# A change to a kernel

A Trainium2 kernel in raw Bass for eight cores. Each change is traced through the code before it is run; then its result is given, and at the end why.

## The inputs

From the reference program:

~~~python
D_MODEL = 1024
BATCH = 4
SEQ = 4096
DEPTH = 1
HEAD_DIM = 64
HEADS_PER_GROUP = D_MODEL // 128
ATT_GROUPS = ((128, 1), (512, 4), (2048, 16))
N_ATT_GROUPS = len(ATT_GROUPS)
N_ATT_HEADS = N_ATT_GROUPS * HEADS_PER_GROUP
ATT_WIDTH = N_ATT_HEADS * HEAD_DIM
ATT_OUT_WIDTH = HEADS_PER_GROUP * HEAD_DIM
ROT_DIM = HEAD_DIM // 4
ROPE_THETA = 500000.0
Q_BLOCK = 128
POOL_WINDOWS = (2, 4, 8, 16)
POOL_GROUPS = len(POOL_WINDOWS)
POOL_GROUP_WIDTH = D_MODEL // 8
POOL_WIDTH = POOL_GROUPS * POOL_GROUP_WIDTH
IN_WIDTH = 3 * ATT_WIDTH + POOL_WIDTH + 2 * D_MODEL
D_FF = -(-8 * D_MODEL // (3 * 256)) * 256
NORM_EPS = 1e-6
kernel_name = "hybrid_dilated_attn_pool_gated_block"
def setup_inputs(seed: int = 0) -> dict:
    key = jax.random.key(seed)
    ks = jax.random.split(key, 16)
    f32 = jnp.float32
    def dense(k, shape, fan_in):
        return jax.random.normal(k, shape, f32) * (fan_in ** -0.5)
    def gain(k, shape):
        return jnp.ones(shape, f32) + 0.02 * jax.random.normal(k, shape, f32)
    return {
        "x": jax.random.normal(ks[0], (BATCH, SEQ, D_MODEL), f32),
        "norm_mix": gain(ks[1], (DEPTH, D_MODEL)),
        "w_in": dense(ks[2], (DEPTH, D_MODEL, IN_WIDTH), D_MODEL),
        "w_pool_group": dense(ks[3], (DEPTH, POOL_GROUPS, POOL_GROUP_WIDTH, POOL_GROUP_WIDTH), POOL_GROUP_WIDTH),
        "pool_scale": gain(ks[4], (DEPTH, POOL_WIDTH)),
        "w_att_branch": dense(ks[5], (DEPTH, ATT_OUT_WIDTH, D_MODEL), ATT_OUT_WIDTH),
        "w_pool_branch": dense(ks[6], (DEPTH, POOL_WIDTH, D_MODEL), POOL_WIDTH),
        "w_out": dense(ks[7], (DEPTH, D_MODEL, D_MODEL), D_MODEL),
        "norm_ffn": gain(ks[8], (DEPTH, D_MODEL)),
        "w_ffn_gate": dense(ks[9], (DEPTH, D_MODEL, D_FF), D_MODEL),
        "w_ffn_up": dense(ks[10], (DEPTH, D_MODEL, D_FF), D_MODEL),
        "w_ffn_down": dense(ks[11], (DEPTH, D_FF, D_MODEL), D_FF),
        "norm_final": gain(ks[12], (D_MODEL,)),
    }
~~~

## The kernel

This version passes the check below. Parts that the changes do not touch are left out, as marked.

~~~python
import numpy as np
import concourse.bass as bass
import concourse.mybir as mybir
from concourse.bass_utils import run_bass_kernel_spmd
from contextlib import ExitStack
from dataclasses import dataclass, field
F32 = mybir.dt.float32
BF16 = mybir.dt.bfloat16
ALU = mybir.AluOpType
AF = mybir.ActivationFunctionType
D = 1024
S = 4096
NT = 2048
DFF = 2816
NJ = 22
EPS = 1e-6
GROUPS = ((128, 1), (512, 4), (2048, 16))
NBLK = (17, 20, 32)
BASE = 16512
UT_H, UT_O, ATT = 0, 8192, 16384
CST, MSK, ONE = 20480, 20608, 21120
A0 = 21248
QK_OFF = (A0, A0 + 3744, A0 + 7968)
V_OFF = (A0 + 2112, A0 + 6048, A0 + 11040)
ACC = A0 + 14112
WP = A0 + 18208
PT = A0 + 21280
RP, RPS, RT1, RT2 = A0 + 22816, A0 + 23584, A0 + 24352, A0 + 24736
TABO = A0 + 25120
NTMP = A0 + 28864
WP2 = A0 + 29888
POOLT = (WP2, A0 + 2048, A0 + 1024, A0)
MERGED, HT4, HT5 = A0 + 3744, A0 + 11936, A0 + 18208
SIG, M12, RING = ACC, ACC + 2048, (TABO, TABO + 2208)
WO = (A0 + 3072, A0 + 24352, A0 + 26656, A0 + 28864, A0 + 29376, A0 + 30912, A0 + 31424, MSK)
ACTT, RS2 = 8192, 19456
FT, SQ2 = ACC, A0
WGU = (TABO, A0 + 3744, A0 + 5792)
WD = (A0 + 7840, A0 + 28192)
SIL = A0 + 10656
OST = (A0 + 27168, A0 + 27680, A0 + 2048, A0 + 2560)
LQK = (4224, 4608, 6144)
TOFF = (0, 2112, 4416)
PIECES = ((2048, 512), (2560, 512), (3072, 512), (3584, 512), (1536, 512), (1024, 512), (512, 512), (0, 512))
LAG, TURN = 15, 5
ADDS = dict(
    one=dict(one=1), vones=dict(vones=1),
    sqa=dict(sq_a=1), sqd=dict(sq_d=1), norm=dict(filled=1, root=2, u=8),
    qk=dict(filled=1, out_a=1), va=dict(filled=1, out_a=1), vd=dict(filled=1, out_d=1),
    gather=dict(rin=32, rps=80), turn=dict(rt=3), back=dict(rout=16, rope=32),
# ... lines 51 to 58 left out
EMPTIED = dict(norm=("root", 1), qk=("out_a", 0), va=("out_a", 0), vd=("out_d", 0), scores=("exp", 0), acc=("acc", 0),
               zhalo=("out_a", 0), z=("out_a", 0), poolmm=("out_a", 0), tanh=("out_a", 0), yp=("out_d", 0),
               light=("gm", 1), yA=("gm", 2), yP=("gm", 1), out=("ht", 0), root2=("root2", 1), down=("ht", 0),
               sil=("sil", 0), actt=("actt", 0))
@dataclass(eq=False)
class Item:
    kind: str
    u: int = 0
    m: int = 0
    c: int = 0
    k: int = 0
    n: int = 512
    part: str = ""
    banks: tuple = ()
    held: tuple = ()
    ref: object = None
    src: object = None
    after: object = None
    at: dict = field(default_factory=dict)
class Plan:
    def __init__(self):
        self.order, self.count = [], dict.fromkeys((s for a in ADDS.values() for s in a), 0)
        self.stood = [None] * 8
        self.nbank, self.nbanks = 0, 4
        self.steps = [(u, s) for u in range(12) for s in range(8)]
        self.ready = [None] * 12
        self.n_item, self.since, self.need, self.even = 0, 0, 1, None
        self.nstep = 0
        self.pend, self.norm_q, self.turns, self.to_gather = [], [], [], []
        self.due = False
        self.marks = {}
        self.ht_at, self.sqf_at, self.sqo_at, self.ft_at, self.fin_at = {}, [None] * 2, [None] * 2, [None] * 2, [None] * 2
        self.tanh_at, self.yp_at, self.branch_at, self.edge_at, self.root_at = {}, {}, {}, {}, [None] * 2
        self.front()
        self.units()
        self.merge_front()
        self.merge()
        self.project()
        self.ffn(0, self.norm_parts(2))
        self.down(0)
        self.ffn(1, self.norm_parts(0))
        self.down_last()
    def put(self, kind, banks=(), **kw):
        it = Item(kind, banks=tuple(banks), **kw)
        it.held = tuple(self.stood[b] for b in it.banks if self.stood[b] is not None)
        for sem, k in ADDS.get(kind, {}).items():
            self.count[sem] += k
        it.at = {**self.count, **self.marks}
        for b in it.banks:
            self.stood[b] = (kind, it)
        self.order.append(it)
        return it
    def emptied_by(self, it, kind, by):
        for b in it.banks:
            if self.stood[b] is not None and self.stood[b][1] is it:
                self.stood[b] = (kind, by)
    def take(self):
        b = 4 + self.nbank % self.nbanks
        self.nbank += 1
        return (b,)
    def tile(self, u, typ, m, part="own", src=None):
        return lambda: self.put("qk", self.take(), u=u, c=typ, m=m, part=part, src=self.source(src))
    def vtile(self, u, blocks, src=None, on_act=False):
        def emit():
            on_dve = u < 2 and not on_act
            it = self.put("vd" if on_dve else "va", self.take(), u=u, ref=blocks, src=self.source(src))
            self.marks["v_d" if on_dve else "v_a", u] = self.count["out_d" if on_dve else "out_a"]
            return it
        return emit
    def source(self, src):
        return self.normed[src] if isinstance(src, int) else src
    def halo(self, u, m=0, src=None):
        return self.tile(u, 1, m, "halo", src)
    def unit_items(self, u):
        items = [self.tile(u, typ, m) for typ in range(2) for m in range(4)]
        items += [self.halo(u, m) for m in range(4 if u % 3 == 2 else 1)]
        blocks = v_blocks(u % 3)
        return items + [self.vtile(u, blocks[b:b + 4]) for b in range(0, len(blocks), 4)], len(items)
    def pair_mode(self, on):
        self.nbanks, self.nbank = 2 if on else 4, 0
    def finish_due(self):
        if self.due and self.norm_q:
            self.put_div()
        self.due = False
    def put_div(self):
        sp, c = self.norm_q.pop(0)
        self.put("div", u=sp, c=c)
    def scores(self, u, s, k=0):
        it = self.put("scores", (0, 1) if k == 0 else (6, 7), u=u, m=s, k=k, c=self.nstep % 3)
        self.nstep += 1
        self.pend.append(it)
    def weighted(self):
        sc = self.pend.pop(0)
        s = sc.m
        self.put("wsum", () if s % 2 else (2, 3), u=sc.u, m=s, ref=sc)
        if s % 2:
            acc = self.put("acc", u=sc.u, m=s // 2)
            self.stood[2] = self.stood[3] = ("acc", acc)
            if sc.u % 3 == 2 and s == 7:
                self.norm_q += [(sc.u // 3, c) for c in range(4)]
    def do_step(self):
        self.finish_due()
        if self.nbanks == 2:
            while self.pend:
                self.weighted()
# ... lines 164 to 166 left out
        else:
            if len(self.pend) > 1:
                self.weighted()
            u, s = self.steps.pop(0)
            self.scores(u, s)
            self.since, self.need = 0, 1 + s % 2 if self.even is None else self.even
        self.due = True
    def turn(self):
        _, u, j = self.turns.pop(0)
        self.put("turn", u=u, m=j)
        if j == 3:
            self.put("back", u=u)
    def finish_turns(self):
        while self.turns:
            self.turn()
    def run(self, item, u_done=None):
        it = item()
        self.n_item += 1
        if u_done is not None:
            self.to_gather.append(u_done)
        if self.to_gather and not self.turns:
            v = self.to_gather.pop(0)
            self.put("gather", u=v)
            self.turns += [(self.n_item + TURN + j, v, j) for j in range(4)]
            self.ready[v] = self.n_item + (LAG if v else 13)
        if self.turns and self.turns[0][0] <= self.n_item:
            self.turn()
        self.since += 1
        if self.since == 2:
            self.finish_due()
        if self.since >= self.need and self.steps:
            r = self.ready[self.steps[0][0]]
            if r is not None and r <= self.n_item:
                if self.steps[0] == (0, 0):
                    self.pair_mode(True)
                self.do_step()
        return it
    def retire(self, u):
        while self.steps and self.steps[0][0] <= u:
            self.do_step()
        while self.pend and self.pend[0].u <= u:
            self.weighted()
    def squares(self, i, c0=0, c1=8, half=-1):
        out = []
        for c in range(c0, c1):
            on_dve = c % 2 if half >= 0 else c in (3, 7)
            out.append(self.put("sqd" if on_dve else "sqa", m=i, c=c, k=half))
        return out
    def norm(self, i, sq, half=-1):
        self.normed[i] = self.put("norm", self.take(), m=i, k=half, ref=sq, after=self.normed[i - 2] if i > 1 else None)
        if i == 5:
            self.marks["u5"] = self.count["u"]
        return self.normed[i]
    def front(self):
        self.normed = [None] * 8
        self.put("one")
        self.put("wp", u=0)
        self.put("vones", u=0)
        self.put("vones", u=1)
        for i in range(3):
            for k in range(2):
                self.put("x", m=i, k=k)
        self.put("wp", u=1)
        b0, b1, b2 = v_blocks(0), v_blocks(1), v_blocks(2)
        sq = {}
        def half_items(h, src):
            return [self.tile(0, typ, h, "half", src) for typ in range(2)] + [self.vtile(0, b0[2 * h:2 * h + 2], src)]
        def of(u, m):
            return [self.tile(u, 0, m, src=m), self.tile(u, 1, m, src=m),
                    self.vtile(u, b0[4 * m:4 * m + 4] if u == 0 else b1[m:16:4], m, u == 0)]
        def norm(i):
            self.norm(i, sq[i])
            if i < 5:
                for k in range(2):
                    self.put("x", m=i + 3, k=k)
            if i < 7:
                sq[i + 1] = self.squares(i + 1)
        self.put("table")
        h0 = self.norm(0, self.squares(0, half=0), 0)
        half1 = self.squares(0, half=1)
        a = half_items(0, h0)
        self.run(a[0])
        h1 = self.norm(0, half1, 1)
        for k in range(2):
            self.put("x", m=3, k=k)
        sq[1] = self.squares(1)
        for item in a[1:] + half_items(1, h1):
            self.run(item)
        norm(1)
        for item in of(1, 0):
            self.run(item)
        norm(2)
        self.put("wp", u=2)
        for item in of(0, 1) + of(1, 1):
            self.run(item)
        norm(3)
        self.put("tab", u=0)
        for item in of(0, 2) + of(1, 2):
            self.run(item)
        norm(4)
        self.put("msk")
        for item in of(0, 3) + of(1, 3):
            self.run(item)
        norm(5)
        self.put("tab", u=1)
        self.run(self.halo(0, 0, 4), 0)
        self.run(self.vtile(0, b0[16:17], 4))
        norm(6)
        norm(7)
        self.put("vones", u=2)
        self.run(self.halo(1, 0, 4), 1)
        self.run(self.vtile(1, b1[16:20], 4))
        self.put("wp", u=3)
        self.put("tab", u=2)
        far = [self.tile(2, typ, m) for typ in range(2) for m in range(4)]
        far += [self.halo(2, m, 7 - m) for m in (3, 2, 1, 0)]
        for k, item in enumerate(far):
            self.run(item, 2 if k == 11 else None)
            if k == 5:
                self.put("wp", u=4)
        for k in range(0, 32, 4):
            self.run(self.vtile(2, b2[k:k + 4]))
        self.put("wp", u=5)
    def units(self):
        for u in range(3, 11):
            self.retire(u - 3)
            items, nqk = self.unit_items(u)
            for k, item in enumerate(items):
                self.run(item, u if k == nqk - 1 else None)
            if u + 3 < 12:
                self.put("wp", u=u + 3)
            if u == 9:
                for gz in range(3):
                    self.put("zw", c=gz)
            if u == 10:
                self.put("zw", c=3)
                self.put("wpg")
    def pooled(self, z):
        while any(p.m == z.m for p in self.b1_pend):
            self.pool_mm()
        k = z.c + 2 + (2 if z.m == 0 else 0)
        self.count["pool"] += k
        p = self.put("pool", c=z.c, m=z.m, n=k, ref=z, after=self.pre_at.get(z.m))
        self.b1_pend.append(p)
        self.pooled_at[z.c, z.m] = p
    def pool_mm(self):
        p = self.b1_pend.pop(0)
        self.pre_at[p.m] = self.put("poolmm", self.take(), c=p.c, m=p.m, ref=p)
        self.marks["poolt"] = self.count["out_a"]
    def z_item(self, gz, tg):
        def emit():
            if len(self.b1_pend) > 2:
                self.pool_mm()
            it = self.put("z", self.take(), c=gz, m=tg, after=self.edge_at.get(gz))
            if tg < 3:
                self.edge_at[gz] = self.put("zedge", c=gz, m=tg, ref=it)
            self.late.append(it)
            return it
        return emit
    def tanh(self, g):
        self.tanh_at[g.m, g.k] = self.put("tanh", m=g.m, k=g.k, ref=g)
        self.emptied_by(g, "tanh", self.tanh_at[g.m, g.k])
    def gate_item(self, n, held=None):
        def emit():
            g = self.put("gate", self.take(), m=n // 2, k=n % 2)
            if held is None:
                self.tanh(g)
            else:
                held.append(g)
            return g
        return emit
    def yp_item(self, it, bank=None):
        def emit():
            self.yp_at[it] = self.put("yp", (bank,) if bank else self.take(), m=it)
        return emit
    def merge_front(self):
        self.retire(8)
        items, nqk = self.unit_items(11)
        for item in items[8:12] + items[16:20]:
            self.run(item)
        self.finish_turns()
        self.pair_mode(False)
        self.put("zhalo", self.take())
        self.late, self.b1_pend, self.pooled_at, self.pre_at = [], [], {}, {}
# ... lines 351 to 353 left out
        self.put("pb", c=0)
        own, vown = items[0:8], items[12:16]
        for item in own[0:4]:
            self.run(item)
        self.retire(9)
        z = [self.z_item(gz, tg) for gz in (3, 2, 1, 0) for tg in range(4)]
# ... lines 360 to 365 left out
        for k, item in enumerate(mix):
# ... lines 367 to 393 left out
        for it in range(4):
            self.yp_item(it)()
        self.put("pb", c=2)
    def gates(self, it):
        s = it % 2
        gs = [self.put("gate", (4 * s + k,), m=it, k=k) for k in range(2)]
        for g in gs:
            self.tanh(g)
    def branches(self, it):
        s = it % 2
        b = self.branch_at[it] = self.put("branches", (4 * s + 2, 4 * s + 3), m=it)
        self.stood[4 * s + 2], self.stood[4 * s + 3] = ("yA", b), ("yP", b)
# ... lines 406 to 409 left out
        for item in g[8:10]:
            item()
        for it in range(32):
# ... lines 413 to 448 left out
    def sumsq(self, c, m, n, k, end=7):
        self.put("sumsq", c=c, m=m, n=n, k=k, ref=self.ht_at[c, m], after=self.sqf_at[c % 2] if c else None)
        if c:
            add = self.sqf_at[c % 2] = self.put("addsq", c=c, m=m, n=n, k=k, part="end" if c == end else "",
                                                after=self.sqo_at[k])
            if c == end:
                self.summed_at = add
# ... lines 456 to 477 left out
    def mean(self, k, bank):
        self.stat_at = self.sqo_at[k] = self.put("mean", (bank,), k=k, src=self.summed_at)
    def root2(self, k):
        m = self.stat[k] if self.stat else self.stat_at
        self.root_at[k] = self.put("root2", k=k, ref=m, after=self.ft_at[k])
        self.emptied_by(m, "root2", self.root_at[k])
    def put_ft(self, m, c):
        self.ft_at[m % 2] = self.put("ft", m=m, c=c, ref=self.root_at[m % 2])
    stat = None
    def norm_parts(self, tg0):
        self.stat = [None, None]
        def squares(tg, c):
            for x_ in (c, c + 1):
                self.sumsq(x_, tg0 + tg, 512, tg)
        def sums(tg):
            self.mean(tg, 4 + tg)
            self.stat[tg] = self.stat_at
        return [x_ for tg in range(2) for x_ in [lambda tg=tg, c=c: squares(tg, c) for c in range(0, 8, 2)]
                + [lambda tg=tg: sums(tg)]]
# ... lines 497 to 524 left out
    def down_last(self):
# ... lines 526 to 534 left out
        def fin():
            dc, t0, n, r = fin_q.pop(0)
            self.fin_at[r.k] = self.put("fin", c=dc, m=t0, n=n, ref=r, k=fk[0])
            fk[0] += 1
        def roots(pi, t0, n):
            m = self.sqo_at[0] = self.put("mean2", (pi % 2,), k=pi, n=n, src=self.summed_at)
            r = self.put("root2", k=pi % 2, n=n, ref=m, src=self.fin_at[pi % 2])
            self.emptied_by(m, "root2", r)
            if pi < 3:
                fin_q.extend((dc, t0, n, r) for dc in range(8))
            return r
        n_, due = 2, None
        for pi, (t0, n) in enumerate(((1024, 512), (1536, 256), (1792, 128), (1920, 128))):
            for dc in range(8):
# ... lines 549 to 556 left out
                if dc == 1 and due:
                    roots(*due)
                for _ in range(min(2 if pi in (0, 3) else 1, len(fin_q))):
                    fin()
            due = (pi, t0, n)
# ... lines 562 to 567 left out
    def __init__(self, eng):
        self.eng, self.met = eng, {}
    def wait_ge(self, sem, value):
        if value > self.met.get(id(sem), 0):
            self.met[id(sem)] = value
            self.eng.wait_ge(sem, value)
def held_value(held):
    kind, it = held
    sem, early = EMPTIED[kind]
    return sem, it.at[sem] - early
class Memory:
    def __init__(self, nc, es):
        self.nc, self.es, self.nview = nc, es, 0
        def dram(name, shape, dt=F32, kind="ExternalInput"):
            return nc.dram_tensor(name, list(shape), dt, kind=kind).ap()
        self.x, self.w_in = dram("x", [128, 8 * 4096]), dram("w_in", [128, 8 * 7168])
        self.tab, self.cst, self.msk = dram("tab", [128, 7488]), dram("cst", [128, 128]), dram("msk", [128, 1024])
        self.wpg, self.wab, self.wpb = dram("wpg", [128, 512]), dram("wab", [128, 4 * D]), dram("wpb", [128, 4 * D])
        self.wout, self.wgu, self.wd = dram("wout", [128, 8 * D]), dram("wgu", [128, 16 * DFF]), dram("wd", [128, 8 * DFF])
        self.oT = dram("oT", [D, NT], kind="ExternalOutput")
        self.rin, self.rout = (dram(n, [2, 32 * 6144], BF16, "Internal") for n in ("rin", "rout"))
        ps_s = es.enter_context(nc.psum_tensor("ps_s", [128, 1024], F32))
        ps_o = es.enter_context(nc.psum_tensor("ps_o", [128, 1024], F32))
        ps_p = es.enter_context(nc.psum_tensor("ps_p", [128, 2048], F32))
        self.ps_score = (ps_s[:, :], ps_p[:, 1024:2048])
        self.ps_o = ps_o[:, :]
        self.bank = [p[:, 512 * i:512 * i + 512] for p, n in ((ps_s, 2), (ps_o, 2), (ps_p, 4)) for i in range(n)]
        f32, bf = self.f32, self.bf
        self.uth, self.uto = (bf(n, o, 16384).rearrange("p (c t) -> p c t", c=8) for n, o in (("uth", UT_H), ("uto", UT_O)))
        self.att = bf("att", ATT, 8192).rearrange("p (c t) -> p c t", c=4)
        self.cstv, self.mskv, self.onev, self.tabv = f32("cst_s", CST, 128), bf("msk_s", MSK, 1024), bf("one_s", ONE, 128), \
            bf("tab_s", TABO, 7488)
        self.wpv = [bf("wp", o, 3072).rearrange("p (c n) -> p c n", c=8) for o in (WP, WP + 1536, WP2)]
        xbuf = [f32("xs", o, 4096) for o in (ATT, ACC, QK_OFF[2])]
        self.piece = [xbuf[i].rearrange("p (c t) -> p c t", c=8) for i in (0, 1, 2, 0, 1, 2, 0, 1)]
        self.half = [xbuf[0][:, 2048 * h:2048 * h + 2048].rearrange("p (c t) -> p c t", c=8) for h in range(2)]
        self.rsv = [f32("rs", NTMP + 512 * j, 512) for j in range(2)]
        self.qk = [bf("qk", QK_OFF[g], LQK[g]) for g in range(3)]
        self.vs = [bf("v", V_OFF[g], NBLK[g] * 192).rearrange("p (b k) -> p b k", k=192) for g in range(3)]
        self.acc2 = f32("acc", ACC, 4096).rearrange("p (e t) -> p e t", e=2)
        self.pts = [bf("pt", PT + 512 * i, 1024) for i in range(3)]
        self.rp, self.rps, self.rt1, self.rt2 = bf("rp", RP, 1536), bf("rps", RPS, 1536), f32("rt", RT1, 384), f32("rt", RT2, 384)
        self.ntm = [f32("ntm", NTMP + 512 * i, 512) for i in range(2)]
        self.zw = [bf("zw", WP + 512 * gz, 1024).rearrange("p (c n) -> p c n", c=8) for gz in range(4)]
        self.wpgv = bf("wpgs", WP + 2048, 512)
        self.zbuf = [[f32("zbuf", (2 * i + k) * 528, 528) for k in range(2)] for i in range(4)]
        self.tab2 = [f32("ta", 4224 + 528 * i, 528) for i in range(2)]
        self.t16 = f32("t16", 5280, 16)
        self.pre = [bf("pre", 5296 + i * 256, 512) for i in range(4)]
        self.poolt = [bf("poolt", o, 2048) for o in POOLT]
# ... lines 618 to 641 left out
    def f32(self, name, off, n):
        return self._at(name, off, n, F32)
    def bf(self, name, off, n):
        return self._at(name, off, n, BF16)
    def _at(self, name, off, n, dt):
        self.nview += 1
        return self.nc.alloc_sbuf_tensor_at(f"{name}_{self.nview}", [128, n], dt, offset=BASE + 4 * off)[:, :]
    def semaphores(self, names):
        for n in names:
            self.sem[n] = self.es.enter_context(self.nc.semaphore(n))
    def u_of(self, i, half=-1):
        t0, n = PIECES[i]
        if half >= 0:
            t0, n = t0 + 256 * half, 256
        return self.uth[:, :, t0:t0 + n] if t0 < 2048 else self.uto[:, :, t0 - 2048:t0 - 2048 + n]
    def x_of(self, i, half=-1):
        return self.piece[i] if half < 0 else self.half[half]
DMA_SEMS = ["cst"] + [f"x{i}" for i in range(8)] + [f"x{i}b" for i in range(8)] + ["msk", "wpg", "rin", "rps", "rout", "rope", "zw", "htin"] + \
    [f"{n}{i}" for n in ("wp", "tab", "wgu", "wd") for i in range(3)] + ["wgua0", "wgua1"] + \
    [f"{n}{i}" for n in ("gg", "ab", "pb") for i in range(2)] + [f"wo{i}" for i in range(8)] + [f"wdl{i}" for i in range(4)] + \
    [f"st{i}" for i in range(10)] + ["sth0", "sth1"]
def x_landed(i, c=0, half=-1):
    if i == 0:
        return "x0b" if half == 1 else "x0"
    return f"x{i}b" if c >= 4 else f"x{i}"
def tile_of(w, o, c, n):
    return w[:, o:o + c * n].rearrange("p (c n) -> p c n", c=c)
def v_blocks(g):
    d = GROUPS[g][1]
    own = [(b, "own", b // (16 // d) + 128 * d * (b % (16 // d))) for b in range(16)]
    return own + [(16 + r, "halo", 2048 - 128 * d + r) for r in range(d)]
def step_blocks(g, s):
    if g == 1:
        r, q0 = s // 2, 2 * (s % 2)
        return [(4 * r + q, 4 * r + q - 1 if q else 16 + r) for q in (q0, q0 + 1)]
    if g == 0:
        return [(b, b - 1 if b else 16) for b in (2 * s, 2 * s + 1)]
    return [(b, 16 + b) for b in (2 * s, 2 * s + 1)]
def mask_of(mskv, g, s):
    o = 0 if g == 2 else (256 if (s == 0 or (g == 1 and s % 2 == 0)) else 512)
    return mskv[:, o:o + 512].unsqueeze(1).broadcast_to([128, 2, 512])
def own_dst(ap, d, m):
    if d == 1:
        return ap[:, 512 * m:512 * m + 512]
    w = 512 // d
    return ap.rearrange("p (r i) -> p r i", r=d)[:, :, w * m:w * m + w]
def by_residue(ap, d):
    return ap if d == 1 else ap.rearrange("p (i r) -> p r i", r=d)
def chunk_view(ap, g, m):
    if g == 0:
        return ap[:, :, 512 * m:512 * m + 512]
    if g == 1:
        return ap[:, :, m:2048:4]
    return ap.rearrange("p e (i r) -> p e r i", r=16)[:, :, 4 * m:4 * m + 4, :]
def chunk_cont(ap, g):
    return ap.rearrange("p (e r i) -> p e r i", e=2, r=4) if g == 2 else ap.rearrange("p (e t) -> p e t", e=2)
def qk_source(it):
    d = GROUPS[it.u % 3][1]
    if it.part == "half":
        return 128 * it.c, "own", 256 * it.m, 256
    if it.part == "own":
        return 128 * it.c, "own", 512 * it.m, 512
    if d == 16:
        return 128, "halo", 512 * it.m, 512
    return 128, "halo", 2048 - 128 * d, 128 * d
def qk_dest(qk, it):
    d = GROUPS[it.u % 3][1]
    if it.part == "half":
        return qk[:, 2048 * it.c + 256 * it.m:2048 * it.c + 256 * it.m + 256]
    if it.part == "own":
        return own_dst(qk[:, 2048 * it.c:2048 * it.c + 2048], d, it.m)
    if d == 16:
        return own_dst(qk[:, 4096:6144], d, it.m)
    return qk[:, 4096:4096 + 128 * d] if d == 1 else qk[:, 4096:4096 + 128 * d].rearrange("p (r i) -> p r i", r=d)
def turn_cols(it):
    g = it.u % 3
    h = LQK[g] // 16
    return h, slice(it.m * h, it.m * h + h), TOFF[g] + it.m * h, TOFF[g] + LQK[g] // 4 + it.m * h
def tensor_program(pe, plan, M):
    S, need = M.sem, Needs(pe)
    tokens = dict(own=M.uto, halo=M.uth)
    def bank_of(it, k=0):
        return M.bank[it.banks[k]]
    def free(it):
        for held in it.held:
            sem, value = held_value(held)
            need.wait_ge(S[sem], value)
    for it in plan.order:
        kind = it.kind
        if kind == "norm":
            u, ps = M.u_of(it.m, it.k), bank_of(it)
            n = u.shape[2]
            need.wait_ge(S["one"], 1)
            free(it)
            for c in range(8):
                sq = it.ref[c]
                sem = "sq_d" if sq.kind == "sqd" else "sq_a"
                need.wait_ge(S[sem], sq.at[sem])
                mm = pe.matmul(ps[:, 0:n], lhsT=M.onev, rhs=u[:, c, :], start=c == 0, stop=c == 7)
            mm.then_inc(S["filled"], 1)
        elif kind == "qk":
            w = M.wpv[it.u % 3]
            wcol, side, col, n = qk_source(it)
            need.wait_ge(S[f"wp{it.u % 3}"], 16 * (it.u // 3 + 1))
            free(it)
            for c in range(8):
                if it.src is not None:
                    need.wait_ge(S["u"], it.src.at["u"] - 7 + c)
                mm = pe.matmul(bank_of(it)[:, 0:n], lhsT=w[:, c, wcol:wcol + 128], rhs=tokens[side][:, c, col:col + n],
                               start=c == 0, stop=c == 7)
            mm.then_inc(S["filled"], 1)
        elif kind in ("va", "vd"):
            w, d = M.wpv[it.u % 3], GROUPS[it.u % 3][1]
            need.wait_ge(S[f"wp{it.u % 3}"], 16 * (it.u // 3 + 1))
            free(it)
            for i, (b, side, t0) in enumerate(it.ref):
                for c in range(8):
                    if it.src is not None:
                        need.wait_ge(S["u"], it.src.at["u"] - 7 + c)
                    mm = pe.matmul(bank_of(it)[:, i * 128:(i + 1) * 128], lhsT=tokens[side][:, c, t0:t0 + 127 * d + 1:d],
                                   rhs=w[:, c, 256:384], start=c == 0, stop=c == 7)
            mm.then_inc(S["filled"], 1)
        elif kind == "scores":
            g = it.u % 3
            qk, ps = M.qk[g], M.ps_score[it.k]
            need.wait_ge(S["rope"], 32 * (it.u + 1))
            free(it)
            for q, (b, pb) in enumerate(step_blocks(g, it.m)):
                for kb, c0 in ((pb, 0), (b, 128)):
                    for e in range(2):
                        pr, o = slice(64 * e, 64 * e + 64), 512 * e + 256 * q + c0
                        mm = pe.matmul(ps[:, o:o + 128], lhsT=qk[pr, 2048 + 128 * kb:2048 + 128 * kb + 128],
                                       rhs=qk[pr, 128 * b:128 * b + 128], start=True, stop=True)
            mm.then_inc(S["scored"], 1)
        elif kind == "wsum":
# ... lines 777 to 781 left out
            need.wait_ge(S["vones"], g + 1)
            free(it)
            for q, (b, pb) in enumerate(step_blocks(g, it.m)):
                for e in range(2):
                    o = 512 * e + 256 * (it.m % 2) + 128 * q
                    p0 = 512 * e + 256 * q
                    pe.matmul(M.ps_o[:, o:o + 128], lhsT=v[:, pb, 64 * e:64 * e + 128], rhs=pt[:, p0:p0 + 128],
                              start=it.m % 2 == 0 and q == 0, stop=False, skip_group_check=True)
                    mm = pe.matmul(M.ps_o[:, o:o + 128], lhsT=v[:, b, 64 * e:64 * e + 128], rhs=pt[:, p0 + 128:p0 + 256],
                                   start=False, stop=it.m % 2 == 1 and q == 1, skip_group_check=True)
            mm.then_inc(S["summed"], 1)
        elif kind == "zhalo":
            need.wait_ge(S["zw"], 64)
            free(it)
            for gz in range(4):
                for c in range(8):
                    mm = pe.matmul(bank_of(it)[:, 16 * gz:16 * gz + 16], lhsT=M.zw[gz][:, c, :], rhs=M.uth[:, c, 2032:2048],
                                   start=c == 0, stop=c == 7)
            mm.then_inc(S["filled"], 1)
        elif kind == "z":
            free(it)
            for c in range(8):
                mm = pe.matmul(bank_of(it), lhsT=M.zw[it.c][:, c, :], rhs=M.uto[:, c, it.m * 512:it.m * 512 + 512],
                               start=c == 0, stop=c == 7)
            mm.then_inc(S["filled"], 1)
        elif kind == "poolmm":
            need.wait_ge(S["pool"], it.ref.at["pool"])
            need.wait_ge(S["wpg"], 16)
            free(it)
            mm = pe.matmul(bank_of(it), lhsT=M.wpgv[:, it.c * 128:it.c * 128 + 128], rhs=M.pre[it.m], start=True, stop=True)
            mm.then_inc(S["filled"], 1)
        elif kind == "gate":
            dc, tg = divmod(it.m, 4)
            need.wait_ge(S[f"gg{dc % 2}"], 32 * (dc // 2 + 1))
            free(it)
            for c in range(8):
                mm = pe.matmul(bank_of(it), lhsT=M.gate_w[dc % 2][it.k][:, c, :], rhs=M.uto[:, c, tg * 512:tg * 512 + 512],
                               start=c == 0, stop=c == 7)
            mm.then_inc(S["filled"], 1)
# ... lines 821 to 862 left out
        elif kind == "mean":
            need.wait_ge(S["sq2d"], it.src.at["sq2d"])
            free(it)
            pe.matmul(bank_of(it), lhsT=M.onev, rhs=M.sqo[it.k], start=True, stop=True).then_inc(S["stat"], 1)
        elif kind == "gu":
            jb, jj = divmod(it.c, 2)
# ... lines 869 to 897 left out
        elif kind == "down":
            t0, n = it.k - 1024, it.n
            need.wait_ge(S[f"wdl{it.c // 2}"], 16)
            need.wait_ge(S["actt"], 44 + 43 + min(it.m, 1))
            free(it)
            for j in range(NJ):
# ... lines 904 to 906 left out
        elif kind == "mean2":
            n = it.n
            need.wait_ge(S["sq2d"], it.src.at["sq2d"])
            free(it)
            pe.matmul(bank_of(it)[:, 0:n], lhsT=M.onev, rhs=M.sqo[0][:, 0:n], start=True, stop=False)
            need.wait_ge(S["sq7"], it.k + 1)
            pe.matmul(bank_of(it)[:, 0:n], lhsT=M.onev, rhs=M.sqo[1][:, 0:n], start=False, stop=True).then_inc(S["stat"], 1)
def ffn_slot(pp, jb):
    n = jb - 2 if pp == 0 else 9 + jb
    return n % 3, n // 3 + 1
def ffn_passed(pp, jb):
    n = (jb - 2 if pp == 0 else 9 + jb) - 3
    return 4 * (n + 3) if n < 9 else 44 + 4 * (n - 8)
def scalar_program(act, plan, M):
    S, need = M.sem, Needs(act)
    eps = M.cstv[:, 96:97]
    den_of = [(64, 128), (0, 64)]
    for it in plan.order:
        kind = it.kind
        if kind == "table":
            need.wait_ge(S["one"], 1)
            act.activation(out=M.rsv[1][:, 0:1], in_=M.onev[:, 0:1], func=AF.Ln)
        elif kind == "sqa":
# ... lines 930 to 1023 left out
        elif kind == "root2":
            n = it.n
            r = M.rs2[it.k][:, 0:n]
            need.wait_ge(S["stat"], it.ref.at["stat"])
            if it.after is not None:
                need.wait_ge(S["ft"], it.after.at["ft"])
            if it.src is not None:
                need.wait_ge(S["fin"], it.src.at["fin"])
            act.activation(out=r, in_=M.bank[it.ref.banks[0]][:, 0:n], func=AF.Ln, scale=1.0, bias=eps).then_inc(S["root2"], 1)
            need.wait_ge(S["root2"], it.at["root2"] - 1)
# ... lines 1034 to 1048 left out
def sumsq_cols(it):
    return slice(it.m, it.m + it.n) if it.m >= 1024 else slice(512 * it.m, 512 * it.m + 512)
def v_views(M, it):
    nb, b0 = len(it.ref), it.ref[0][0]
    by = it.ref[1][0] - b0 if nb > 1 else 1
    out = M.vs[it.u % 3][:, b0:b0 + by * (nb - 1) + 1:by, :].rearrange("p b (h k) -> p b h k", k=64)[:, :, 0:3:2, :]
    return out, M.bank[it.banks[0]][:, 0:nb * 128].rearrange("p (b h k) -> p b h k", b=nb, h=2)
def vector_program(dve, plan, M):
    S, need = M.sem, Needs(dve)
    for it in plan.order:
        kind = it.kind
        if kind == "one":
            dve.memset(M.onev, 1.0 / D).then_inc(S["one"], 1)
        elif kind == "vones":
            if it.u == 2:
                need.wait_ge(S["u"], it.at["u5"])
            dve.memset(M.vs[it.u][:, :, 64:128], 1.0).then_inc(S["vones"], 1)
        elif kind == "sqd":
# ... lines 1067 to 1069 left out
            dve.tensor_tensor(out=M.u_of(it.m, it.k)[:, it.c, :], in0=x, in1=x, op=ALU.mult).then_inc(S["sq_d"], 1)
        elif kind == "norm":
            u, x = M.u_of(it.m, it.k), M.x_of(it.m, it.k)
            o = 256 * max(it.k, 0)
# ... lines 1074 to 1082 left out
        elif kind == "turn":
            h, cols, cs, sn = turn_cols(it)
            rt = it.at["rt"] - 3
            need.wait_ge(S["rps"], 80 * (it.u + 1))
            need.wait_ge(S[f"tab{it.u % 3}"], 16)
            need.wait_ge(S["rt"], rt)
            dve.tensor_tensor(out=M.rt1[:, 0:h], in0=M.rp[:, cols], in1=M.tabv[:, cs:cs + h], op=ALU.mult).then_inc(S["rt"], 1)
            dve.tensor_tensor(out=M.rt2[:, 0:h], in0=M.rps[:, cols], in1=M.tabv[:, sn:sn + h], op=ALU.mult).then_inc(S["rt"], 1)
            need.wait_ge(S["rt"], rt + 2)
            dve.tensor_tensor(out=M.rp[:, cols], in0=M.rt1[:, 0:h], in1=M.rt2[:, 0:h], op=ALU.add).then_inc(S["rt"], 1)
        elif kind == "scores":
            both = M.pts[it.c].rearrange("p (e k) -> p e k", e=2)
            need.wait_ge(S["exp"], it.at["exp"])
            need.wait_ge(S["msk"], 16)
            dve.tensor_tensor(out=both, in0=both, in1=mask_of(M.mskv, it.u % 3, it.m), op=ALU.mult).then_inc(S["masked"], 1)
        elif kind == "acc":
            g = it.u % 3
            po, av = chunk_cont(M.ps_o, g), chunk_view(M.acc2, g, it.m)
            need.wait_ge(S["summed"], it.at["summed"])
            if g == 0:
                if it.u:
                    need.wait_ge(S["att"], 8 * (it.u // 3 - 1) + 2 * (it.m + 1))
                else:
                    need.wait_ge(S["u"], plan.normed[7].at["u"])
                dve.tensor_copy(out=av, in_=po).then_inc(S["acc"], 1)
            else:
                need.wait_ge(S["acc"], it.at["acc"] - 1)
                dve.tensor_tensor(out=av, in0=po, in1=av, op=ALU.add).then_inc(S["acc"], 1)
        elif kind == "div":
            cols = slice(512 * it.c, 512 * it.c + 512)
            need.wait_ge(S["den"], it.at["den"])
            for e in range(2):
                pr = slice(64 * e, 64 * e + 64)
                dve.tensor_tensor(out=M.att[pr, it.u, cols], in0=M.acc2[pr, e, cols], in1=M.ntm[it.c % 2][pr, :],
                                  op=ALU.mult).then_inc(S["att"], 1)
        elif kind == "pool":
            gz, tg, z = it.c, it.m, M.zbuf[it.c][it.m % 2]
            cur, lo, sh, done = z, 0, 1, it.at["pool"] - it.n
            need.wait_ge(S["out_a"], it.ref.at["out_a"])
# ... lines 1122 to 1130 left out
            need.wait_ge(S["pool"], done)
            if it.after is not None:
                need.wait_ge(S["filled"], it.after.at["filled"])
            dve.scalar_tensor_tensor(out=M.pre[tg], in0=cur[:, 16:528], scalar=1.0 / 2 ** (gz + 1), in1=z[:, 16:528],
# ... lines 1135 to 1178 left out
        elif kind == "addsq":
# ... lines 1180 to 1182 left out
            if it.part == "end":
                if it.after is not None:
                    need.wait_ge(S["stat"], it.after.at["stat"])
                out = M.sqo[it.k][:, 0:it.n]
# ... lines 1187 to 1209 left out
                need.wait_ge(S[f"st{k}"], 16 * (it.k // 10))
            dve.scalar_tensor_tensor(out=M.ost[k][:, 0:it.n], in0=M.ht[it.c][:, it.m:it.m + it.n],
                                     scalar=M.cstv[:, 16 + it.c:17 + it.c], in1=M.rs2[it.ref.k][:, 0:it.n], op0=ALU.mult,
                                     op1=ALU.mult).then_inc(S["fin"], 1)
        elif kind == "hgmul":
            need.wait_ge(S["root2"], it.ref.at["root2"])
            need.wait_ge(S["hg"], 4 * it.c + 4)
            dve.tensor_tensor(out=M.hg[it.c], in0=M.hg[it.c], in1=M.rs2[1][:, 0:128].unsqueeze(1).broadcast_to([128, 4, 128]),
                              op=ALU.mult).then_inc(S["hgm"], 1)
def gpsimd_program(pool, plan, M):
    S, need = M.sem, Needs(pool)
    for it in plan.order:
        kind = it.kind
        if kind == "wp":
            u = it.u
            if u == 1:
                need.wait_ge(S["x0b"], 16)
            elif u == 2:
                need.wait_ge(S["x3b"], 16)
            elif u == 3:
                need.wait_ge(S["filled"], it.at["filled"])
                need.wait_ge(S["rps"], 80)
            elif u > 3:
                need.wait_ge(S["filled"], it.at["filled"])
                need.wait_ge(S["summed"], it.at["summed"])
            pool.dma_start(out=M.wpv[u % 3], in_=tile_of(M.w_in, 3072 * u, 8, 384)).then_inc(S[f"wp{u % 3}"], 16)
        elif kind == "tab":
            g = it.u
            if g < 2:
                need.wait_ge(S["x3b" if g == 0 else "x4b"], 16)
            cols = slice(TOFF[g], TOFF[g] + LQK[g] // 2)
            pool.dma_start(out=M.tabv[:, cols], in_=M.tab[:, cols]).then_inc(S[f"tab{g}"], 16)
        elif kind == "msk":
            need.wait_ge(S["x4b"], 16)
            pool.dma_start(out=M.mskv, in_=M.msk).then_inc(S["msk"], 16)
        elif kind == "back":
            g = it.u % 3
            n = LQK[g]
            s = M.rout[it.u % 2, 0:32 * n]
            rows = s.rearrange("(q x) -> q x", x=n)
            need.wait_ge(S["rt"], it.at["rt"])
            pool.dma_start(out=s.rearrange("(p x) -> p x", x=n // 4), in_=M.rp[:, 0:n // 4]).then_inc(S["rout"], 16)
            need.wait_ge(S["rout"], 16 * (it.u + 1))
            for e in range(2):
                pool.dma_start(out=M.qk[g][64 * e:64 * e + 16, :], in_=rows[16 * e:16 * e + 16, :]).then_inc(S["rope"], 16)
        elif kind == "zw":
            need.wait_ge(S["filled"], it.at["filled"])
            pool.dma_start(out=M.zw[it.c], in_=tile_of(M.w_in, 36864 + 1024 * it.c, 8, 128)).then_inc(S["zw"], 16)
        elif kind == "wpg":
# ... lines 1259 to 1289 left out
        elif kind == "wgu":
# ... lines 1291 to 1294 left out
            pool.dma_start(out=M.wguv[i], in_=tile_of(M.wgu, 4096 * it.c, 8, 512)).then_inc(S[f"wgu{i}"], 16)
        elif kind == "wd" and not it.part:
            if it.c >= 2:
                need.wait_ge(S["downd"], 4 * (it.c - 1))
            pool.dma_start(out=M.wdv[it.c % 2], in_=tile_of(M.wd, 5632 * it.c, NJ, 256)).then_inc(S[f"wd{it.c % 2}"], 16)
        elif kind == "wd":
            need.wait_ge(S["downd"], 12 if it.c == 0 else 16)
            if it.c >= 2:
                need.wait_ge(S["fu"], 88)
            pool.dma_start(out=M.wdv[it.c], in_=tile_of(M.wd, 5632 * it.c, NJ, 256)).then_inc(S[f"wdl{it.c}"], 16)
def sync_program(sp, plan, M):
    S, need = M.sem, Needs(sp)
    sp.dma_start(out=M.cstv, in_=M.cst).then_inc(S["cst"], 16)
    for it in plan.order:
        kind = it.kind
        if kind == "x" and it.m == 0:
            sp.dma_start(out=M.half[it.k], in_=tile_of(M.x, 2048 * it.k, 8, 256)).then_inc(S["x0b" if it.k else "x0"], 16)
        elif kind == "x":
            if it.m > 2:
                need.wait_ge(S["u"], plan.normed[it.m - 3].at["u"])
            sp.dma_start(out=M.piece[it.m][:, 4 * it.k:4 * it.k + 4, :],
                         in_=tile_of(M.x, 4096 * it.m + 2048 * it.k, 4, 512)).then_inc(S[x_landed(it.m, 4 * it.k)], 16)
        elif kind == "gather":
            u, g = it.u, it.u % 3
            n = LQK[g]
            s = M.rin[u % 2, 0:32 * n]
            rows, fine = s.rearrange("(q x) -> q x", x=n), s.rearrange("(p x) -> p x", x=n // 4)
            need.wait_ge(S["out_a"], it.at["out_a"])
            for e in range(2):
                sp.dma_start(out=rows[16 * e:16 * e + 16, :], in_=M.qk[g][64 * e:64 * e + 16, :]).then_inc(S["rin"], 16)
            need.wait_ge(S["rin"], 32 * (u + 1))
            need.wait_ge(S["rout"], 16 * u)
            sp.dma_start(out=M.rp[:, 0:n // 4], in_=fine).then_inc(S["rps"], 16)
            for e in range(2):
                for h in range(2):
# ... lines 1330 to 1355 left out
def build_program():
    nc = bass.Bass("TRN2", target_bir_lowering=False)
    plan = Plan()
    with ExitStack() as es:
        M = Memory(nc, es)
        M.semaphores(dict.fromkeys([*plan.count, *DMA_SEMS]))
        with nc.Block() as block:
            @block.tensor
            def _(pe):
                tensor_program(pe, plan, M)
            @block.scalar
            def _(act):
                scalar_program(act, plan, M)
            @block.vector
            def _(dve):
                vector_program(dve, plan, M)
            @block.gpsimd
            def _(pool):
                gpsimd_program(pool, plan, M)
            @block.sync
            def _(sp):
                sync_program(sp, plan, M)
    return nc
_NC_CACHE = {}
def _host_consts(hf):
# ... lines 1381 to 1384 left out
    cs, sn = np.cos(ang).astype(f32), np.sin(ang).astype(f32)
    tab = np.zeros((128, 7488), f32)
    for g, (_, d) in enumerate(GROUPS):
        h = 128 * d
        own = 2048 + np.arange(2048).reshape(2048 // d, d).T.reshape(-1)
        halo = 2048 - h + np.arange(h).reshape(128, d).T.reshape(-1)
        cols = np.concatenate([own, own, halo])
        n = len(cols) // 4
        for p in range(128):
# ... lines 1394 to 1414 left out
    def tiled(w, cols, n):
        k = w.shape[0] // 128
        t = w[:, cols].reshape(k, 128, len(cols) // n, n).transpose(1, 2, 0, 3)
        return np.ascontiguousarray(t.reshape(128, -1))
# ... lines 1419 to 1439 left out
        tab, msk = _host_consts(hf)
# ... lines 1441 to 1468 left out
~~~

## The check

Each version is built for the chip and then run in the instruction-level simulator with its race detector on. The run must end, and the outputs must be finite and agree with the reference within bounds. A version can fail by a data race, a semaphore race, a deadlock, NaN or inf, wrong values, a read of memory that it has not written, or a refusal by the build. The simulator fills memory that was never written with NaN and refuses most reads of bytes that still belong to an earlier tile.

## Change 1, to the kernel above

~~~diff
--- before.py
+++ after.py
@@ -74,12 +74,13 @@
     ref: object = None
     src: object = None
     after: object = None
+    side: list = None
     at: dict = field(default_factory=dict)
 class Plan:
     def __init__(self):
         self.order, self.count = [], dict.fromkeys((s for a in ADDS.values() for s in a), 0)
         self.stood = [None] * 8
-        self.nbank, self.nbanks = 0, 4
+        self.nbank, self.nbanks = 0, 8
         self.steps = [(u, s) for u in range(12) for s in range(8)]
         self.ready = [None] * 12
         self.n_item, self.since, self.need, self.even = 0, 0, 1, None
@@ -113,7 +114,7 @@
             if self.stood[b] is not None and self.stood[b][1] is it:
                 self.stood[b] = (kind, by)
     def take(self):
-        b = 4 + self.nbank % self.nbanks
+        b = 8 - self.nbanks + self.nbank % self.nbanks if self.nbanks > 2 else 4 + self.nbank % 2
         self.nbank += 1
         return (b,)
     def tile(self, u, typ, m, part="own", src=None):
@@ -125,6 +126,12 @@
             self.marks["v_d" if on_dve else "v_a", u] = self.count["out_d" if on_dve else "out_a"]
             return it
         return emit
+    def side_by_side(self, items):
+        for item in items:
+            self.run(item)
+        items = self.order[-len(items):]
+        for it in items:
+            it.side = items
     def source(self, src):
         return self.normed[src] if isinstance(src, int) else src
     def halo(self, u, m=0, src=None):
@@ -245,46 +252,59 @@
         h0 = self.norm(0, self.squares(0, half=0), 0)
         half1 = self.squares(0, half=1)
         a = half_items(0, h0)
-        self.run(a[0])
+        self.side_by_side(a[0:2])
+        self.run(a[2])
         h1 = self.norm(0, half1, 1)
         for k in range(2):
             self.put("x", m=3, k=k)
         sq[1] = self.squares(1)
-        for item in a[1:] + half_items(1, h1):
-            self.run(item)
+        a = half_items(1, h1)
+        self.side_by_side(a[0:2])
+        self.run(a[2])
+        a = of(1, 0)
+        self.run(a[0])
+        self.run(a[1])
         norm(1)
-        for item in of(1, 0):
-            self.run(item)
+        self.put("wp", u=2)
+        self.run(a[2])
+        a, b = of(0, 1), of(1, 1)
+        self.side_by_side(a[0:2] + b[0:2])
         norm(2)
-        self.put("wp", u=2)
-        for item in of(0, 1) + of(1, 1):
-            self.run(item)
+        self.run(a[2])
+        self.run(b[2])
+        a, b = of(0, 2), of(1, 2)
+        self.side_by_side(a[0:2] + b[0:2])
         norm(3)
         self.put("tab", u=0)
-        for item in of(0, 2) + of(1, 2):
+        self.run(a[2])
+        self.run(b[2])
+        for item in of(0, 3):
             self.run(item)
         norm(4)
         self.put("msk")
-        for item in of(0, 3) + of(1, 3):
+        self.run(self.halo(0, 0, 4), 0)
+        self.run(self.vtile(0, b0[16:17], 4))
+        for item in of(1, 3):
             self.run(item)
         norm(5)
+        self.put("wp", u=3)
         self.put("tab", u=1)
-        self.run(self.halo(0, 0, 4), 0)
-        self.run(self.vtile(0, b0[16:17], 4))
-        norm(6)
-        norm(7)
         self.put("vones", u=2)
         self.run(self.halo(1, 0, 4), 1)
         self.run(self.vtile(1, b1[16:20], 4))
-        self.put("wp", u=3)
-        self.put("tab", u=2)
+        self.pair_mode(False)
         far = [self.tile(2, typ, m) for typ in range(2) for m in range(4)]
-        far += [self.halo(2, m, 7 - m) for m in (3, 2, 1, 0)]
+        far += [self.halo(2, m, 7 - m) for m in (3, 2)]
+        far += [self.vtile(2, b2[k:k + 4]) for k in range(0, 16, 4)]
+        far += [self.halo(2, m, 7 - m) for m in (1, 0)]
         for k, item in enumerate(far):
-            self.run(item, 2 if k == 11 else None)
+            if k in (4, 11):
+                norm(6 if k == 4 else 7)
+            self.run(item, 2 if k == 15 else None)
             if k == 5:
+                self.put("tab", u=2)
                 self.put("wp", u=4)
-        for k in range(0, 32, 4):
+        for k in range(16, 32, 4):
             self.run(self.vtile(2, b2[k:k + 4]))
         self.put("wp", u=5)
     def units(self):
@@ -739,6 +759,20 @@
                 need.wait_ge(S[sem], sq.at[sem])
                 mm = pe.matmul(ps[:, 0:n], lhsT=M.onev, rhs=u[:, c, :], start=c == 0, stop=c == 7)
             mm.then_inc(S["filled"], 1)
+        elif it.side is not None:
+            if it is not it.side[0]:
+                continue
+            for one in it.side:
+                need.wait_ge(S[f"wp{one.u % 3}"], 16 * (one.u // 3 + 1))
+                free(one)
+            for c in range(8):
+                need.wait_ge(S["u"], it.src.at["u"] - 7 + c)
+                for one in it.side:
+                    wcol, side, col, n = qk_source(one)
+                    mm = pe.matmul(bank_of(one)[:, 0:n], lhsT=M.wpv[one.u % 3][:, c, wcol:wcol + 128],
+                                   rhs=tokens[side][:, c, col:col + n], start=c == 0, stop=c == 7)
+                    if c == 7:
+                        mm.then_inc(S["filled"], 1)
         elif kind == "qk":
             w = M.wpv[it.u % 3]
             wcol, side, col, n = qk_source(it)
@@ -1222,10 +1256,8 @@
         kind = it.kind
         if kind == "wp":
             u = it.u
-            if u == 1:
-                need.wait_ge(S["x0b"], 16)
-            elif u == 2:
-                need.wait_ge(S["x3b"], 16)
+            if u == 2:
+                need.wait_ge(S["x2b"], 16)
             elif u == 3:
                 need.wait_ge(S["filled"], it.at["filled"])
                 need.wait_ge(S["rps"], 80)
@@ -1236,11 +1268,11 @@
         elif kind == "tab":
             g = it.u
             if g < 2:
-                need.wait_ge(S["x3b" if g == 0 else "x4b"], 16)
+                need.wait_ge(S["x4b" if g == 0 else "x6b"], 16)
             cols = slice(TOFF[g], TOFF[g] + LQK[g] // 2)
             pool.dma_start(out=M.tabv[:, cols], in_=M.tab[:, cols]).then_inc(S[f"tab{g}"], 16)
         elif kind == "msk":
-            need.wait_ge(S["x4b"], 16)
+            need.wait_ge(S["x5b"], 16)
             pool.dma_start(out=M.mskv, in_=M.msk).then_inc(S["msk"], 16)
         elif kind == "back":
             g = it.u % 3
@@ -1308,6 +1340,8 @@
     for it in plan.order:
         kind = it.kind
         if kind == "x" and it.m == 0:
+            if it.k == 1:
+                need.wait_ge(S["x0"], 16)
             sp.dma_start(out=M.half[it.k], in_=tile_of(M.x, 2048 * it.k, 8, 256)).then_inc(S["x0b" if it.k else "x0"], 16)
         elif kind == "x":
             if it.m > 2:
~~~

### Trace

1. The hunks, in order.
- `Item` gains `side`. `nbanks` starts at 8, and `take` gives banks 0..7 at 8, 4..7 at 4, and 4,5 at 2.
- `side_by_side` runs items and links them.
- `front` is reordered. Early tiles become side groups, and unit 0's halo moves ahead of `of(1, 3)`. `wp` 3, `tab` 1 and `vones` 2 move up. `pair_mode(False)` is added. The `far` list now holds 16 items, with norm(6) before k=4 and norm(7) before k=11.
- PE gets a branch that interleaves side groups over several banks.
- Pool waits change: `wp` 1 has none, `wp` 2 waits x2b, `tab` waits x4b/x6b, `msk` waits x5b.
- SP waits x0 before the second half piece.

2. Is the side list contiguous in `order`? `run` may also insert gathers, turns and steps. The last side group ends at item 19. `to_gather` first fills at `halo(0, 0, 4)`, and `ready[0]` is None until then. So `self.order[-len(items):]` holds exactly the tiles.

3. Does the side branch keep `filled` in step? Each item increments once, at `c == 7`, in list order, and ADDS counts one per qk. Every `src` in a group is the same norm: of(0,1) and of(1,1) both resolve to normed[1], already put. The groups sit in different banks (4..7, then 3..6), so one `start` cannot clear another's written bits; the Trainium skill's PSUM page puts the zero region at one bank. This closes.

4. The takes in 8-bank mode: h0→0, tiles 1,2, v 3, h1→4, halves 5,6,7, of(1,0) 0,1, norm1 2, v 3, side 4..7, norm2 0, v 1,2, side 3..6, norm3 7, v 0,1, of(0,3) 2,3,4, norm4 5, halo0 6, v 7, of(1,3) 0,1,2, norm5 3, halo1 4, v 5. Each reuse goes through `held` and `free`. Scores on (0,1) and wsum on (2,3) now find earlier tenants there, and both branches call `free(it)`. Banks close.

5. Pool order: wp0, wp1, wp2 (x2b), tab0 (x4b), msk (x5b), wp3, tab1 (x6b), back 0, and so on. x4 waits the u of norm 1, x6 that of norm 3; neither needs a later Pool item. wp3 waits `rps` 80, which gather 0 on SP gives, and gather 0 needs only `out_a` and its own rin. wp3 overwrites unit 0's weights after `filled` covers `vtile(0, b0[16:17])`. wp4 at k=5 follows unit 1's last tile. No cycle here.

6. SP's x0 wait is met by the DMA just issued. This closes.

7. Piece 5 lies in `xbuf[2]` at QK_OFF[2], words A0+7968 to A0+12064, over all of `qk[2]` and part of `vs[2]`. Who orders the first unit 2 copies after norm 5's reads on DVE? `vones` 2 waits `it.at["u5"]`. Previously the far copies came after norm(7), whose `after` is normed[5]. Now far 0..3 come after norm(5) only. Far 1 lands in bank 5, held by unit 1's vd, which DVE empties after its norm 5 operations. Far 0 lands in bank 4, held by halo1, an ACT copy, and its `src` is None. The ACT `qk` branch is left out, so whether it waits on u5 is not shown. This race stays possible.

8. Where does the first step fall? Item counts: 3, 6, 8, 9, 13, 15, 19, 21, 24, then halo0 is item 25. The gather follows at once, so `ready[0]` = 25 + 13 = 38, with turns at 30..33. Next come v 26, of(1,3) 27..29, halo1 30, v 31, and far k is item 32+k. So step (0,0) comes at k=6, after the new `pair_mode(False)`; pair mode then switches on properly. Turns j=0..3 fall at items 30..33 and `back` 0 after the last. Gather 1 comes at item 34.

9. Which DVE items follow that step? In pair mode the next `do_step` first runs `while self.pend: self.weighted()`. If the first pair took (0,0) and (0,1), that puts wsum 0, wsum 1 and `acc` with u=0, m=0. On DVE this acc takes `need.wait_ge(S["u"], plan.normed[7].at["u"])`, because ACC is also xbuf[1], holding piece 7. The `u` increments of norm 7 come from DVE itself. So the acc must follow norm(7) in plan order, or DVE waits for its own later instruction.

10. Does it? norm(7) is put just before far 11 runs. After the step at k=6, `since` is 0; k=7..10 bring it to 4, and k=11 to 5. With a pair spacing of 4 or less, the second `do_step` comes at k≤10, ahead of norm(7); with 5 it comes just after. Before the change norm(7) preceded all far items, so the question could not arise.

11. The spacing is set in the left-out lines of `do_step`, so it must be bounded from outside. The single-step branch spaces steps by `1 + s % 2`, or 3 per two steps. Pair mode runs from unit 0 at least through unit 8: 36 pairs. In the old order it starts at item 41, and the items run to 51 + 48 + 48 + 28 + 8 = 183, so about 142 items, or 3.9 per pair. Units of 14 items give 3.5 per pair. A spacing of 5 would leave a backlog for `retire` at each unit of 14 items. Both figures point to 3 or 4, though the value is not printed.

12. With 4, the order on DVE is: masks for scores 0 and 1, then at k=10 acc(0, m=0), and only afterwards the eight operations of norm 7. DVE blocks at acc with `u` eight short. ACT and PE then stall on DVE, and the run cannot end. Nothing else increments `u`.

13. Does norm(6) at k=4 have the same trouble? No DVE wait before it needs normed[6]: the turns need rps, tab and rt, and `vones` 2 needs u5. The halos with src 6 and 7 are far 14 and 15, after both norms. This closes.

14. Weighing. The banks, side groups and Pool order hold. Two places rest on moved order: far 0's copy over piece 5, a possible race if ACT has no u5 wait, and acc(0,0) placed ahead of norm(7), which hangs on every schedule if pairs are spaced by 4 or less. The pacing arithmetic makes the second the more likely. The forecast is that DVE waits on its own later `u` increments and the run does not end.

Verdict before the run: it deadlocks (chance of passing: 36 in 100).

### Result

The version deadlocked.

~~~text
DeadlockException: Deadlock detected!
simulate(): machine quiescent with 5 timeline(s) still parked — deadlock:
  Core 0: DVE waits for an instruction of its own.
  Core 0: DVE is stuck at I-11585 (EventSemaphore, just before kernel.py:1141): u (Sem106) is 64 and must be >= 72. DVE I-11597 (TensorScalarPtr, kernel.py:1111) would add 1, but comes 12 instructions after this wait, on the same engine; 7 more instructions would add to it.
  Core 0: PL is stuck at I-13364 (EventSemaphore, just before kernel.py:1283): rt (Sem111) is 21 and must be >= 24. DVE I-11592 (TensorTensor, kernel.py:1123) would add 1, but comes 7 instructions after I-11585, where DVE is stuck; 122 more instructions would add to it.
  Core 0: SP is stuck at I-13623 (EventSemaphore, just before kernel.py:1358): out_a (Sem107) is 36 and must be >= 39. ACT I-9965 (Activation, kernel.py:994) would add 1, but comes 7 instructions after I-9958, where ACT is stuck; 250 more instructions would add to it.
  Core 0: PE is stuck at I-1114 (EventSemaphore, just before kernel.py:822): masked (Sem116) is 2 and must be >= 3. DVE I-11588 (TensorTensor, kernel.py:1131) would add 1, but comes 3 instructions after I-11585, where DVE is stuck; 93 more instructions would add to it.
  Core 0: ACT is stuck at I-9958 (EventSemaphore, just before kernel.py:998): scored (Sem114) is 4 and must be >= 5. PE I-1141 (Matmult, kernel.py:807) would add 1, but comes 27 instructions after I-1114, where PE is stuck; 91 more instructions would add to it.
~~~

## Trying a fix

Steps 9 to 12 found it: DVE stops in acc(0, 0) at `u` 64, needing norm 7's 72. `rt` 21 puts that acc at k=9, a spacing of 3, so `norm(7)` must be put before far 9 runs; k=8 leaves one item of margin.

~~~diff
--- before.py
+++ after.py
@@ -299,5 +299,5 @@
         far += [self.halo(2, m, 7 - m) for m in (1, 0)]
         for k, item in enumerate(far):
-            if k in (4, 11):
+            if k in (4, 8):
                 norm(6 if k == 4 else 7)
             self.run(item, 2 if k == 15 else None)
~~~

DVE now gets norm 7's eight increments before acc(0, 0). Its squares are placed at k=4 and piece 7 waits only for norm 4, so nothing norm 7 needs follows it. Its bank comes from `take` and is freed through `held`. Step 7's copy over piece 5 raised no race although `out_a` 36 shows far 0 to 12 copied. The later units have not run yet, so a fault there could still show. Chance of passing: 82 in 100.

The patched version passed the check.

The run confirms that norm 7 put before far 8 lets acc(0, 0) proceed, and that the later units hold no fault the check finds; nothing was run on a chip. The patch cures the fault and keeps the early steps. It gives up three items of tile work between norms 6 and 7. Raising the 13 in `ready[0]` to delay the first step was another place to mend; no run tested it.

## Why change 1 failed

The deciding rule comes from the printed order: an engine cannot pass its own wait, so where that engine alone raises the semaphore, the instructions whose increments the wait needs must stand before it on that engine. Before the change, norm(7) was put before every far tile, so its `u` came first on DVE. The Trainium skill's tensor engine page gives VectorE a strict FIFO queue, so a chip would hang too (not run).

The trace in hindsight. The forecast was right. Steps 9 and 10 decided it: the acc waits for norm 7, which comes later in the plan.

Step 11 is false in "51 + 48 + 48 + 28 + 8 = 183": `retire(8)` precedes the last eight items, so 36 pairs end by item 175, about 3.7 items each. Step 11 rested on left-out lines and inference. The result settles the spacing: unit 1's third turn, at item 41, stands before the acc and its last, at item 42, after it. The second pair therefore came at far 9, a spacing of 3, so step 12's "With 4" is not what happened.

Step 1 is false in that `tab` 1 moves up: it stays after norm 5 and ahead of norm 6, and now comes after `wp` 3 and unit 0's halo instead of before them. Nothing in the verdict rests on it.

Step 7's open race also rests on left-out lines. The patched version still copies far 0 before norm 7 and passed, so the simulator saw none.

To carry over. When a change moves an instruction that raises a semaphore later in one engine's order, or a wait for it earlier, list every wait on that engine for its increments and check that each still comes after the increments it needs. Here that included the acc that overwrites the buffer the norm reads.
